# A change to a kernel

A Trainium2 kernel in raw Bass. Each change is traced through the code before it is run; then its result is given, and at the end why.

## The inputs

From the reference program:

~~~python
D_MODEL = 2048
BATCH = 1
SEQ = 512
DEPTH = 1
D_PLE = 256
RMS_EPS = 1e-6
POOL_WINDOWS = (2, 4, 8, 16)
N_POOL_GROUPS = 4
POOL_GROUP_DIM = 128
D_POOL = N_POOL_GROUPS * POOL_GROUP_DIM
N_HEADS = 12
QK_NOPE_DIM = 128
QK_ROPE_DIM = 64
QK_HEAD_DIM = QK_NOPE_DIM + QK_ROPE_DIM
V_HEAD_DIM = 128
Q_LORA_RANK = 512
KV_LORA_RANK = 512
D_ATTN = N_HEADS * V_HEAD_DIM
ROPE_THETA = 10000.0
Q_BLOCK = 128
D_MIX = D_POOL + D_ATTN
D_IN = D_POOL + Q_LORA_RANK + KV_LORA_RANK + QK_ROPE_DIM
PEER_HEADS = 8
PEER_N_KEYS = 128
PEER_N_EXPERTS = PEER_N_KEYS * PEER_N_KEYS
PEER_TOPK = 16
PEER_HALF_DIM = 128
PEER_QUERY_DIM = 2 * PEER_HALF_DIM
PEER_TOKEN_CHUNK = 128
PEER_V_SCALE = 0.5
kernel_name = "hymba_pool_mla_peer_block"
_drawn_inputs = setup_inputs
def setup_inputs(seed: int = 0) -> dict:
    key = jax.random.key(seed)
    ks = jax.random.split(key, 24)
    f32 = jnp.float32
    nrm = lambda k, shape, sc: jax.random.normal(k, shape, f32) * sc
    gain = lambda k, shape: 1.0 + 0.02 * jax.random.normal(k, shape, f32)
    L = DEPTH
    return {
        "x": jax.random.normal(ks[0], (BATCH, SEQ, D_MODEL), f32),
        "p": jax.random.normal(ks[1], (DEPTH, BATCH, SEQ, D_PLE), f32),
        "positions": jnp.broadcast_to(jnp.arange(SEQ, dtype=jnp.int32), (BATCH, SEQ)),
        "mix_norm_g": gain(ks[2], (L, D_MODEL)),
        "w_in": nrm(ks[3], (L, D_MODEL, D_IN), D_MODEL ** -0.5),
        "pool_w": nrm(ks[4], (L, N_POOL_GROUPS, POOL_GROUP_DIM, POOL_GROUP_DIM), POOL_GROUP_DIM ** -0.5),
        "pool_scale": gain(ks[5], (L, D_POOL)),
        "q_norm_g": gain(ks[6], (L, Q_LORA_RANK)),
        "w_uq": nrm(ks[7], (L, Q_LORA_RANK, N_HEADS * QK_HEAD_DIM), Q_LORA_RANK ** -0.5),
        "kv_norm_g": gain(ks[8], (L, KV_LORA_RANK)),
        "w_ukv": nrm(ks[9], (L, KV_LORA_RANK, N_HEADS * (QK_NOPE_DIM + V_HEAD_DIM)), KV_LORA_RANK ** -0.5),
        "w_o": nrm(ks[10], (L, D_MIX, D_MODEL), D_MIX ** -0.5),
        "ffn_norm_g": gain(ks[11], (L, D_MODEL)),
        "peer_wq": nrm(ks[12], (L, D_MODEL, PEER_HEADS * PEER_QUERY_DIM), D_MODEL ** -0.5),
        "peer_sub_keys": nrm(ks[13], (L, PEER_HEADS, 2, PEER_N_KEYS, PEER_HALF_DIM), PEER_HALF_DIM ** -0.5),
        "peer_u": nrm(ks[14], (L, PEER_N_EXPERTS, D_MODEL), D_MODEL ** -0.5),
        "peer_v": nrm(ks[15], (L, PEER_N_EXPERTS, D_MODEL), PEER_V_SCALE),
        "ple_norm_g": gain(ks[16], (L, D_MODEL)),
        "ple_w_gate": nrm(ks[17], (L, D_MODEL, D_MODEL), D_MODEL ** -0.5),
        "ple_w_proj": nrm(ks[18], (L, D_PLE, D_MODEL), D_PLE ** -0.5),
        "final_norm_g": gain(ks[19], (D_MODEL,)),
    }
def setup_inputs(seed=0):
    import zlib
    import numpy as np
    out = dict(_drawn_inputs(seed))
    spreads = {}
    factors = {'pool_scale': 18.488,
     'q_norm_g': 5.738,
     'kv_norm_g': 4.477,
     'ple_norm_g': 64.0,
     'final_norm_g': 8.472,
     'ffn_norm_g': 5.907}
    for name, (base, spread) in spreads.items():
        noise = np.random.default_rng([zlib.crc32(name.encode()), seed]).standard_normal(out[name].shape)
        drawn = base * np.exp(spread * noise) if base else spread * noise
        out[name] = __import__('jax').numpy.asarray(drawn.astype(out[name].dtype))
    for name, factor in factors.items():
        out[name] = (out[name] * factor).astype(out[name].dtype)
    return out
~~~

## The kernel

This version passes the check below. Parts that the changes do not touch are left out, as marked.

~~~python
from contextlib import ExitStack
import concourse.bass as bass
import numpy as np
from concourse import mybir
F32 = mybir.dt.float32
F32R = mybir.dt.float32r
BF16 = mybir.dt.bfloat16
U32 = mybir.dt.uint32
I32 = mybir.dt.int32
ALU = mybir.AluOpType
ACT = mybir.ActivationFunctionType
AX = mybir.AxisListType
P = 128
T = 512
D = 2048
DC = D // P
TC = T // P
# ... lines 18 to 23 left out
PH = 8
TOPK = 16
FULL = TOPK // 2
PAIRS_ALL = FULL * TOPK + TOPK - FULL
# ... lines 28 to 42 left out
U_WO = U_HEAD + HEADS
U_WQ = U_WO + DC
GROUP = 4
N_GROUPS = NK // GROUP
U_ALONE = U_WQ + 2 * PH + 2 * (PH - 1)
# ... lines 48 to 52 left out
U_PEER = U_WQ + 2 * PH + N_GROUPS
# ... lines 54 to 63 left out
TB = 32
N_TB = TW // TB
PUT_TB = P // TB
ONE_TB = N_TB - PUT_TB
OH = 8
# ... lines 69 to 75 stand in the diff
KEPT_GROUPS = N_GROUPS - 1
KEPT = {1: 6, 3: 7}
def build_block(nc, x_t, p_t, positions, gains, consts, rope_cols, pool_inv, w_in, pool_w, w_head, w_v,
                w_o, w_q, keys, u_t, u_rows, v_t, v, w_proj, w_gate, out_t):
    ctx = ExitStack()
    with ctx:
# ... lines 82 to 84 left out
        def at(name, offset, shape, dtype=F32):
            return nc.alloc_sbuf_tensor_at(name, shape, dtype, offset=base + offset)
        K = 1024
# ... lines 88 to 91 left out
        h_at, one, two, rest = 40 * K, 72 * K, 136 * K, 200 * K
# ... lines 93 to 100 left out
        ident = at("ident", rest, [P, P])
        iota = at("iota", rest + 512, [P, P])
        ones = at("ones", rest + K, [P, P])
        ident_b = at("ident_b", rest + K + 512, [P, P], BF16)
        mask_b = at("mask_b", rest + K + 768, [P, P], BF16)
        gain = at("gain", rest + 2 * K, [P, N_GAIN])
        rope_c = at("rope_c", rest + 2 * K + 320, [P, 3])
        p_inv = at("p_inv", rest + 2 * K + 352, [P, 4, 16])
        neg_max = at("neg_max", rest + 2 * K + 640, [P, TC])
        row_sum = at("row_sum", rest + 2 * K + 672, [P, TC])
        row_inv = at("row_inv", rest + 2 * K + 704, [P, TC])
        rinv = at("rinv", rest + 3 * K, [P, T])
        diag = at("diag", rest + 3 * K, [P, TC, P])
        table = at("table", rest + 5 * K, [P, T])
        acc = table
        x_rows = at("x_rows", rest + 7 * K, [P, D])
        zeros = x_rows
        expert = at("expert", rest + 15 * K, [P, PH, TOPK], U32)
        gate_rows = at("gate_rows", rest + 15 * K + 512, [P, ROWS])
        dots = at("dots", rest + 16 * K, [P, ROWS])
# ... lines 121 to 127 stand in the diff
        expert_b = at("expert_b", rest + 18 * K + 64, [P, ROWS_B], U32)
        gate_rows_b = at("gate_rows_b", rest + 18 * K + 256, [P, ROWS_B])
        dots_b = at("dots_b", rest + 18 * K + 448, [P, ROWS_B])
        mix_b = at("mix_b", rest + 18 * K + 640, [P, ROWS_B])
# ... lines 132 to 153 left out
        k_all = at("k_all", one, [P, 2 * PH, NK])
        q_f = [at(f"q_f{i}", one + (8 + 2 * i) * K, [P, T]) for i in range(2)]
        s_f = [at(f"s_f{i}", one + (12 + 2 * i) * K, [P, TC, NK]) for i in range(2)]
# ... lines 157 to 168 stand in the diff
        put_gate = at("put_gate", rest + 19 * K + 320, [P, PH, TOPK])
        t_v = [at(f"t_v{i}", one + 48 * K + 256 * i, [P, TC, TOPK]) for i in range(2)]
# ... lines 171 to 178 left out
        hk_ij = at("hk_ij", one, [P, N_OH, 2 * OH, RUN], BF16)
        hk_g = at("hk_g", one + 3584, [P, N_OH, 3 * OH, RUN], BF16)
        hk_gate = at("hk_gate", one + 8960, [P, N_OH * OH])
        one_ij = [at(f"one_ij{i}", one + 9856 + 4 * K * i, [P, 2 * OH, NK // RUN, RUN], BF16) for i in range(2)]
        one_g = [at(f"one_g{i}", one + 9856 + 8 * K + 6 * K * i, [P, 3 * OH, NK // RUN, RUN], BF16) for i in range(2)]
        iota_b = at("iota_b", one + 9856 + 20 * K, [P, NK // RUN, RUN], BF16)
# ... lines 185 to 201 left out
        early_row = [at(f"early_row{i}", (8 + 16 * i) * K, [P, D]) for i in range(2)]
        row = [at(f"row{i}", one + o, [P, D])
# ... lines 204 to 207 left out
        sq_h = [at(f"sq_h{i}", one + (52 + 2 * i) * K - 256, [P, T]) for i in range(2)]
# ... lines 209 to 213 left out
        def sem(name):
            return ctx.enter_context(nc.semaphore(name))
# ... lines 216 to 232 left out
        stat_sum, stat_var, stat_std, stat_inv = (sem(f"stat_{n}") for n in ("sum", "var", "std", "inv"))
# ... lines 234 to 265 left out
        acc_step = sem("acc_step")
        keys_in = sem("keys_in")
        q_ready = sem("q_ready")
        s_done = sem("s_done")
        s_ready = sem("s_ready")
# ... lines 271 to 277 left out
        zeros_made, zeros_stored = sem("zeros_made"), sem("zeros_stored")
# ... lines 279 to 290 left out
        e_scaled, e_gelu, e_gated, e_hi, e_ready = (
            sem(f"e_{n}") for n in ("scaled", "gelu", "gated", "hi", "ready"))
# ... lines 293 to 295 left out
        b_cleared = sem("b_cleared")
        stage_ready, stage_used = sem("stage_ready"), sem("stage_used")
# ... lines 298 to 303 stand in the diff
        p_in = sem("p_in")
        p_hi, p_ready = sem("p_hi"), sem("p_ready")
        x3_hi_ready, x3_ready, h3_sq = (sem(f"x3_{n}") for n in ("hi", "ready", "sq"))
# ... lines 307 to 314 left out
        ACC = DC + 1
# ... lines 316 to 319 left out
        def chunk(tensor, n):
# ... lines 321 to 333 stand in the diff
            return tuple(p for p in range(12) if p not in skipped)
# ... lines 335 to 349 stand in the diff
        assert first_place(G_DOT) == ALL_ROWS and first_place(N_GROUPS - 1) == 2 * ALL_ROWS
        assert first_a(N_GROUPS - 1) == ROWS and first_b(N_GROUPS - 1) == ROWS_B
        def kept(q, c):
            return q in KEPT and c == 3
        def adds_before(g):
            if isinstance(g, int) and g >= KEPT_GROUPS:
                return (16 - len(KEPT)) * KEPT_GROUPS + len(KEPT) + 16 * (g - KEPT_GROUPS)
            return (16 - len(KEPT)) * g
        def adds_until(g, q, c, keeping):
            left_out = keeping and not (isinstance(g, int) and g == KEPT_GROUPS - 1)
            return adds_before(g) + 4 * q + c + 1 - (sum(k < q for k in KEPT) if left_out else 0)
# ... lines 361 to 389 left out
        def _(sp):
# ... lines 391 to 432 left out
            for n in range(2, HEADS):
                load_unit(n + U_HEAD, head_w(n))
                if n - 2 < 2 * PUT_TB:
                    b, half = divmod(n - 2, 2)
                    sp.dma_start(g_dram[b, :, 64 * half:64 * half + 64, :],
                                 zeros[:, :].rearrange("p (i t) -> p i t", t=TB)).then_inc(zeros_stored, 16)
# ... lines 439 to 441 left out
            sp.wait_ge(weights_used, U_WQ)
# ... lines 443 to 452 left out
            def store_block(b, s):
                sp.wait_ge(g_out, (TB // OH) * 2 * (b + 1))
                if b == ONE_TB - 1:
                    sp.dma_start(g_dram[b + PUT_TB, :, 0:TOPK, :], g_blk[s][:, 0:TOPK, :]).then_inc(g_first, 16)
                else:
                    sp.dma_start(g_dram[b + PUT_TB], g_blk[s][:, :, :]).then_inc(g_stored[s], 16)
# ... lines 459 to 466 left out
            sp.wait_ge(gates_put, 16 * TOPK * PH)
# ... lines 468 to 484 left out
            def peer_group(g, par, first=False, last=False):
# ... lines 486 to 492 left out
                for q in range(4):
                    load_peer(g, 3 + q - (1 if last else 0), par, v_t, g * 4 + q, first=first)
                    if last and q == 1:
                        sp.wait_ge(row_done, 2 * ALL_ROWS)
# ... lines 497 to 518 left out
        def _(pe):
# ... lines 520 to 542 left out
            def unit_x2(u, slot, k, **more):
                unit(u, slot, bank[k][:, :], all_x1(x2_hi), all_x1(x2_lo), **more)
# ... lines 545 to 556 left out
            unit_x1(0, 0, 0, before=lambda b: pe.wait_ge(x1_ready, b + 1))
# ... lines 558 to 674 left out
            unit_x1(U_WO, U_WO % 2, 0, before=last_head)
            unit_x1(U_WO + 1, (U_WO + 1) % 2, 1)
            with pe.Fori(1, DC // 2) as i:
# ... lines 678 to 680 left out
            def key_scores(n, k):
                pe.wait_ge(q_ready, n + 1)
                for t in range(TC):
                    mm = pe.matmul(bank[2 + k][:, t * P:(t + 1) * P], q_f[k][:, t * P:(t + 1) * P],
                                   chunk(k_all, n), start=True, stop=True)
                mm.then_inc(s_done, 1)
            pe.wait_ge(h_ready, DC - 1)
            unit_x2(U_WQ, U_WQ % 2, 0, before=lambda b: pe.wait_ge(x2_ready, b + 1))
            pe.wait_ge(acc_step, ACC)
            pe.matmul(bank[7][:, :], ones[:, :], acc[:, :], start=True, stop=True).then_inc(stat_sum, 1)
            unit_x2(U_WQ + 1, (U_WQ + 1) % 2, 1)
            pe.wait_ge(keys_in, 16)
            key_scores(0, 0)
            def spill(n, k, u, slot, quarter_done=None):
# ... lines 695 to 712 stand in the diff
                for n in (2 * i, 2 * i + 1):
                    pe.wait_ge(stage_ready, n + 1)
                    for j in range(2):
# ... lines 716 to 721 stand in the diff
                    pe.wait_ge(g_out, (TB // OH) * 2 * ONE_TB)
                else:
                    pe.wait_ge(rows_out, 4 + i - 1)
# ... lines 725 to 727 left out
            def alone(e, quarter_done=None):
                spill(2 * (PH - 1) + e, e % 2, U_ALONE + e, (U_ALONE + e) % 2, quarter_done=quarter_done)
            def last_scores(quarter):
                if quarter == 1:
# ... lines 732 to 742 stand in the diff
            pe.wait_ge(stage_ready, 9)
            pe.matmul(bank[2][:, 2:4], stage[0][:, 0, :], ident[:, 0:2], start=True, stop=True).then_inc(col_made, 1)
            for e in range(3, 6):
                alone(e)
            pe.wait_ge(topk_step, PER_TOPK * PH)
            pe.wait_ge(s_ready, 2 * PH)
# ... lines 749 to 816 left out
            def free_bank(g, q, c, keeping, first):
                before = [k for k in range(q) if not (keeping and kept(k, c))]
                if before:
                    pe.wait_ge(v_added, adds_until(g, before[-1], c, keeping))
# ... lines 821 to 824 left out
            def second_product(g, par, q, u, slot, first=False, keeping=True, ends=False):
# ... lines 826 to 829 left out
                for c in range(4):
                    holds = keeping and kept(q, c)
                    if holds and first:
                        pe.wait_ge(rows_out, 8)
# ... lines 834 to 841 left out
            def peer_group(g, par, first=False, last=False, ends=False):
                keeping = not last
                for k, scaled in enumerate((g * GROUP, g * GROUP + 1, g * GROUP + 3)[:2 if last else 3]):
# ... lines 845 to 849 left out
                    if last:
                        if k == 0:
                            pe.wait_ge(row_done, 2 * ALL_ROWS)
# ... lines 853 to 887 left out
            unit_x2(U_GATE, U_GATE % 2, 0, before=lambda b: pe.wait_ge(x3_ready, b + 1))
            pe.wait_ge(dve_proj_out, DC // 2)
            pe.wait_ge(acc_step, 2 * ACC)
            pe.matmul(bank[7][:, :], ones[:, :], acc[:, :], start=True, stop=True).then_inc(stat_sum, 1)
# ... lines 892 to 901 left out
            def sums_ahead(quarter):
                if quarter == 2:
                    pe.wait_ge(acc_step, 3 * ACC - 1)
# ... lines 905 to 916 left out
        def _(act):
            def hi(u, slot, halves=(0, 1), n=8, ahead=0):
                slot = place(u, slot)
                for s in halves:
                    act.wait_ge(raw_loaded[s], 16 * u + (16 - 16 * ahead))
                    if s == 0 and not (isinstance(u, int) and u < 2):
                        act.wait_ge(weights_used, u - 1)
                    act.activation(w_hi[slot][:, 8 * s:8 * s + n, :], raw[s][:, 0:n, :], ACT.Copy)\
                       .then_inc(hi_ready, 1)
# ... lines 926 to 1036 left out
            def residual_out(n, k):
# ... lines 1038 to 1043 left out
                if not isinstance(n, int):
                    alone()
                    act.wait_ge(acc_step, n)
# ... lines 1047 to 1049 left out
            with act.Fori(1, DC // 2) as i:
                for k in range(2):
                    residual_out(2 * i + k, k)
            def score_out(n, k):
                act.wait_ge(s_done, n + 1)
                act.activation(s_f[k][:, :, :].rearrange("p t n -> p (t n)"), bank[2 + k][:, :], ACT.Copy)\
                   .then_inc(s_ready, 1)
            def gates(hd):
                act.wait_ge(gate_in, hd + 1)
                act.activation(b_exp[:, :, :], b_exp[:, :, :], ACT.Exp).then_inc(gate_exp, 1)
            def spill(n, k, u):
                if not isinstance(n, int) or n >= 1:
                    alone()
                    act.wait_ge(spill_stored, 16 * n)
                act.wait_ge(weights_used, u + 1)
                act.activation(h_out[:, :], bank[4 + k][:, 0:TW], ACT.Copy).then_inc(spill_out, 1)
                act.wait_ge(spill_out, n + 1)
                act.dma_start(h_dram[n], h_out[:, :]).then_inc(spill_stored, 16)
            hi(U_WQ + 1, (U_WQ + 1) % 2)
# ... lines 1069 to 1089 stand in the diff
                for j in range(2):
                    c = 2 * n + j
                    ins = act.activation(stage[n % 4][:, j, :], h[:, c, T - P:T], ACT.Copy,
                                         scale=gain[:, c + G_FFN - C_GAIN:c + G_FFN - C_GAIN + 1])
                ins.then_inc(stage_ready, 1)
# ... lines 1095 to 1120 stand in the diff
                    act.activation(stage[0][:, 0, SHARE * TK:P], rinv[:, TD:TD + P - SHARE * TK], ACT.Copy)\
                       .then_inc(stage_ready, 1)
                if e == 5:
                    def spread(i):
                        return bank[i][:, P:TW].rearrange("p (q t) -> p q t", t=OH).unsqueeze(3)\
                            .to_broadcast([P, N_OH, OH, RUN])
# ... lines 1127 to 1132 left out
                    act.wait_ge(topk_step, PER_TOPK * PH)
                    hi(U_ALONE + PLAIN - 1, (U_ALONE + PLAIN - 1) % 2, halves=(0,))
                    act.wait_ge(b_cleared, 2)
                    for q in range(SHARE):
                        if q == 2:
                            hi(U_ALONE + PLAIN - 1, (U_ALONE + PLAIN - 1) % 2, halves=(1,))
# ... lines 1139 to 1163 left out
            def hi_half(e, half):
                hi(U_ALONE + e, (U_ALONE + e) % 2, halves=(half,))
# ... lines 1166 to 1171 stand in the diff
                b, e = divmod(q, TB // OH)
                if e == 0:
# ... lines 1174 to 1187 left out
            for b in range(ONE_TB - 2, ONE_TB):
                act.activation(g_tile[0][:, b + PUT_TB, :, :], g_blk[b % 2][:, 0:GROUP, :], ACT.Copy).then_inc(g_copied, 1)
            def rows_evict_b(i):
# ... lines 1191 to 1194 left out
                act.activation(x_rows_b[:, 4 * P * i:4 * P * (i + 1)], bank[6 + i % 2][:, :], ACT.Copy).then_inc(rows_out, 1)
# ... lines 1196 to 1204 left out
            def third_hi(c):
# ... lines 1206 to 1209 left out
                if c >= 2:
                    act.wait_ge(acc_step, ACC + c)
                act.activation(sq_h[c % 2][:, :], h[:, c, :], ACT.Square).then_inc(h3_sq, 1)
            def peer_group(g, par, first=False, last=False):
                p = g * GROUP + 1
                def between(k, j, a):
                    hi_peer(g, k, par, halves=(0,), first=first)
                    gelu(j)
# ... lines 1218 to 1224 stand in the diff
                    act.wait_ge(g_done, 2 * (TB // OH) * ONE_TB)
                    gelu(0)
# ... lines 1227 to 1248 left out
                for q in range(4):
                    if last and q == 3:
                        hi(U_PROJ, U_PROJ % 2, ahead=N_AHEAD)
                    elif last:
                        hi_peer(g, 3 + q, par)
                    elif q and not (first and q == 3):
                        hi_peer(g, 4 + q, par, first=first)
                    elif q:
                        hi_peer(1, 0, 1)
                    if last and q == 1:
                        act.wait_ge(p_in, 16)
# ... lines 1260 to 1266 stand in the diff
            peer_group(0, 0, first=True)
            peer_group(1, 1)
            with act.Fori(1, G_DOT // 2) as g2:
                peer_group(2 * g2, 0)
                peer_group(2 * g2 + 1, 1)
            peer_group(G_DOT - 1, 0)
            act.wait_ge(row_done, ALL_ROWS)
            act.activation(mix[:, :], dots[:, :], ACT.Gelu_apprx_tanh, scale=rinv_col[:, 0:1]).then_inc(dots_gelu, 1)
            act.activation(mix_b[:, :], dots_b[:, :], ACT.Gelu_apprx_tanh, scale=rinv_col[:, 2:3]).then_inc(dots_gelu, 1)
            peer_group(G_DOT, 1)
            with act.Fori(G_DOT // 2 + 1, N_GROUPS // 2 - 1) as g2:
# ... lines 1278 to 1281 left out
            for n in range(0, DC, 2):
                if n == 8:
                    hi(U_GATE, U_GATE % 2, ahead=N_AHEAD)
                act.wait_ge(proj_done, n + 1 - n // 8)
                act.activation(proj[:, n, :], bank[n % 8][:, :], ACT.Copy).then_inc(act_proj_out, 1)
            hi(U_GATE + 1, (U_GATE + 1) % 2, ahead=N_AHEAD)
            std(4, rinv)
            def gate_out(n, k, more=True):
                if more:
                    hi(n + U_GATE + 1, (U_GATE + 1 + k) % 2, ahead=N_AHEAD)
# ... lines 1292 to 1309 left out
        def _(dve):
# ... lines 1311 to 1327 left out
            def inverse(k, buf, n):
                dve.wait_ge(stat_sum, k + 1)
                dve.tensor_scalar(buf[:, :], bank[7][:, :], 1.0 / n, EPS, ALU.mult, ALU.add).then_inc(stat_var, 1)
# ... lines 1331 to 1362 left out
            for i in range(1, 4):
                dve.wait_ge(x_added, 3 + i)
                dve.tensor_tensor(x_acc[0][:, :], x_acc[0][:, :], x_acc[i][:, :], ALU.add).then_inc(x_added, 1)
# ... lines 1366 to 1481 left out
            def acc_clear():
                dve.memset(acc[:, :], 0.0).then_inc(acc_step, 1)
            def acc_add(a, n, b, squares):
                dve.wait_ge(squares, n + 1)
                dve.wait_ge(acc_step, ACC * a + n + 1)
                dve.tensor_tensor(acc[:, :], acc[:, :], bank[b][:, :], ALU.add).then_inc(acc_step, 1)
            acc_clear()
            dve.wait_ge(x_again, 64)
            with dve.Fori(0, DC // 2) as i:
                for k in range(2):
# ... lines 1492 to 1494 left out
                    dve.tensor_tensor(chunk(h, n), bank[k][:, :], chunk(h, n), ALU.add).then_inc(h_ready, 1)
# ... lines 1496 to 1514 left out
            def query_out(n, k, u):
                dve.wait_ge(weights_used, u + 1)
                dve.tensor_tensor(q_f[k][:, :], bank[k][:, :], rinv[:, :], ALU.mult).then_inc(q_ready, 1)
# ... lines 1518 to 1547 left out
            def keys_and_gates(step, hd, between=lambda: None):
# ... lines 1549 to 1584 left out
                for p in range(2):
                    dve.tensor_reduce(chosen(p), picked[p][:, :, :].rearrange("p (t k) m -> p t k m", t=TC),
                                      AX.X, ALU.add)
# ... lines 1588 to 1591 left out
                dve.scalar_tensor_tensor(of_head(expert), i_of[:, TCD, :], float(NK), j_of[:, TCD, :], ALU.mult, ALU.add)
                dve.scalar_tensor_tensor(of_head(expert_c), i_of[:, TCD - 1, :], float(NK), j_of[:, TCD - 1, :],
                                         ALU.mult, ALU.add)
                dve.scalar_tensor_tensor(pair_e[:, 0, :], j_of[:, 0, :], float(NK * TB),
                                         rope_c[:, 2:3].to_broadcast([P, TOPK]), ALU.mult, ALU.add)
                step(dve.tensor_scalar(pair_e[:, 1, :], i_of[:, 0, :], float(TB), None, ALU.mult))
                step(dve.tensor_tensor(of_head(cell), pair_e[:, 0, :], pair_e[:, 1, :], ALU.add))
            lo(U_WQ + 1, (U_WQ + 1) % 2)
            inverse(3, rinv, D)
            dve.tensor_copy(ranks[:, :], iota[:, 0:TOPK]).then_inc(consts_done, 1)
            dve.wait_ge(consts_done, 5)
            query_out(0, 0, U_WQ)
            lo(U_WQ + 2, U_WQ % 2)
            query_out(1, 1, U_WQ + 1)
            def lo_half(u, slot, half):
# ... lines 1607 to 1613 stand in the diff
                lo(u + 2, even, halves=(1,))
                query_out(2 * i, 0, u)
                half_topk(step, 2 * i - 1, 1)
# ... lines 1617 to 1640 stand in the diff
            def row_mix(k, b, loads, before, part_b=False):
                to = row_acc_b if part_b else row_acc
                dve.wait_ge(row_in[b], 16 * loads)
                dve.wait_ge(row_done, before)
                if isinstance(k, int) and k == 0:
                    dve.tensor_scalar(to[:, :], row[b][:, :], column(mix_b if part_b else mix, k), None, ALU.mult)\
                       .then_inc(row_done, 1)
# ... lines 1648 to 1656 stand in the diff
                    return hk_g[:, :, OH * part:OH * (part + 1), 0]
                gates_left = hk_gate[:, :].rearrange("p (q t) -> p q t", t=OH)
                dve.wait_ge(hk_ready, 2)
                for part in range(2):
                    dve.tensor_tensor(gates_left, gates_left, first_of(part), ALU.subtract).then_inc(hk_split, 1)
                    dve.wait_ge(hk_split, 2 * part + 1)
                    dve.tensor_copy(hk_g[:, :, OH * (part + 1):OH * (part + 2), :],
                                    gates_left.unsqueeze(3).to_broadcast([P, N_OH, OH, RUN])).then_inc(hk_split, 1)
                    dve.wait_ge(hk_split, 2 * part + 2)
            def one_hots(q, s):
                runs = [P, OH, NK // RUN, RUN]
                both = [P, 2 * OH, NK // RUN, RUN]
# ... lines 1669 to 1682 left out
            lo(U_ALONE + 7, (U_ALONE + 7) % 2, halves=(0,))
# ... lines 1684 to 1690 stand in the diff
                for i in range(GATE_UNITS):
                    for half in range(2):
                        if min(begun(i) + 1 + half, N_OH - 1) == q:
# ... lines 1694 to 1700 stand in the diff
                if m == GROUP - 1:
# ... lines 1702 to 1707 left out
            def gate(j, m, par, n):
                dve.wait_ge(e_gelu, j + 1)
                dve.wait_ge(g_in[par], 16 * n + 16)
                if isinstance(j, int) and j <= GROUP:
# ... lines 1712 to 1718 left out
            def add_acc(i):
                dve.wait_ge(acc_turned, i + 1)
                hc = h[:, 4 * i:4 * i + 4, T - P:T]
                dve.tensor_tensor(hc, bank[6 + i % 2][:, :].rearrange("p (c k) -> p c k", k=P), hc, ALU.add)\
# ... lines 1723 to 1729 left out
            def peer_group(g, g2, par, first=False, last=False, rows=lambda position: None):
# ... lines 1731 to 1781 left out
                def add_v(q, c):
# ... lines 1783 to 1790 left out
                    dve.tensor_tensor(hc, out[:, 0:TD], hc, ALU.add).then_inc(v_added, 1)
                for q in range(4):
# ... lines 1793 to 1814 left out
                    elif q == 2:
                        rows(9)
                    elif q == 1:
                        rows(7)
                    elif q == 3:
# ... lines 1820 to 1830 left out
            def third_lo(c):
                dve.wait_ge(x3_hi_ready, c + 1)
# ... lines 1833 to 1838 stand in the diff
                        return
# ... lines 1840 to 1844 left out
                return row_at
# ... lines 1846 to 1857 stand in the diff
                    n = first_place(g) + a_places(g)[s]
                    if g == G_DOT and s == 0:
                        dve.wait_ge(dots_gelu, 2)
# ... lines 1861 to 1870 stand in the diff
                peer_group(g, g // 2, g % 2, rows=dots_of(g))
            for g in range(G_DOT, N_GROUPS - 1):
# ... lines 1873 to 1881 left out
            for c in range(6, DC):
                third_lo(c)
                if c in (9, 11, 13):
                    proj_out(c - 8)
                if c == 8:
                    lo(U_PROJ + 1, (U_PROJ + 1) % 2)
            proj_out(7)
            lo(U_GATE, U_GATE % 2)
            for n in range(9, DC, 2):
                proj_out(n)
            lo(U_GATE + 1, (U_GATE + 1) % 2)
            inverse(4, rinv, D)
            acc_clear()
            def gate_out(n, k, more=True):
# ... lines 1896 to 1902 left out
                dve.tensor_tensor(chunk(h, n), chunk(h, n), g_mul[:, :], ALU.add).then_inc(h_end, 1)
                if not isinstance(n, int) or n < DC - 1:
                    acc_add(2, n, 2 + k, end_sq)
            gate_out(0, 0, more=False)
            with dve.Fori(0, (DC - 2) // 2) as i:
# ... lines 1908 to 1910 left out
            dve.tensor_scalar(neg_max[:, :], bank[6][:, 0:2 * TC:2], 1.0 / D, EPS, ALU.mult, ALU.add)
            gate_out(DC - 1, 1, more=False)
            dve.wait_ge(h_end, DC)
            dve.tensor_tensor(sq_h[0][:, :], h[:, DC - 1, :], h[:, DC - 1, :], ALU.mult).then_inc(end_sq, 1)
# ... lines 1915 to 1928 left out
        def _(pool):
# ... lines 1930 to 1935 left out
            for g, w in enumerate(WINDOWS):
# ... lines 1937 to 1940 left out
                for e in range(g + 1):
                    s = 2 ** e
                    win_do(pool.tensor_tensor(win[i][:, s:T], src[:, s:T], src[:, 0:T - s], ALU.add))
# ... lines 1944 to 1954 left out
            with pool.Fori(1, HEADS // 2) as i:
# ... lines 1956 to 1958 left out
            def put_gate_of(hd, k):
# ... lines 1960 to 1963 left out
                pool.indirect_dma_start(g_dram.rearrange("b j i t -> (b j i t)").unsqueeze(1),
                                        bass.IndirectOffsetOnAxis(ap=cell[:, hd, k:k + 1], axis=0),
# ... lines 1966 to 1976 stand in the diff
                if before >= 0:
                    pool.wait_ge(row_done, before + 1)
                if index is None:
                    index, table = expert[:, n // TOPK, n % TOPK:n % TOPK + 1], u_rows
                pool.indirect_dma_start(into[:, :], None, table, bass.IndirectOffsetOnAxis(ap=index, axis=0))\
                    .then_inc(row_in[b], 16)
            def load_group(g, table, start=0):
                for n in range(start, group_rows(g)):
                    if n in a_places(g):
                        k = first_a(g) + a_places(g).index(n)
                        index = expert[:, k // TOPK, k % TOPK:k % TOPK + 1]
                    else:
                        k = first_b(g) + b_places(g).index(n)
# ... lines 1990 to 2014 stand in the diff
            pool.wait_ge(expert_b_in, 16 * 2 * SHARE)
            pool.wait_ge(raw_loaded[1], 16 * (peer_unit(0, 3) + 1))
            for g in range(G_DOT):
# ... lines 2018 to 2027 stand in the diff
    return np.asarray(g).reshape(-1, P).T
# ... lines 2029 to 2043 left out
def kernel(x, p, positions, mix_norm_g, w_in, pool_w, pool_scale, q_norm_g, w_uq, kv_norm_g, w_ukv, w_o,
# ... lines 2045 to 2083 left out
    got = run_bass_kernel_spmd(nc, [{f"in_{n}": v for n, v in arrays.items()}], core_ids=[0])
    return got.results[0]["out_t"].transpose(2, 1, 0).reshape(1, T, D)
~~~

## The check

Each version is built for the chip and then run in the instruction-level simulator with its race detector on. The run must end, and the outputs must be finite and agree with the reference within bounds. A version can fail by a data race, a semaphore race, a deadlock, NaN or inf, wrong values, a read of memory that it has not written, or a refusal by the build. The simulator fills memory that was never written with NaN and refuses most reads of bytes that still belong to an earlier tile.

## Change 1, to the kernel above

~~~diff
--- before.py
+++ after.py
@@ -69,7 +69,9 @@
 N_OH = ONE_TB * TB // OH
 RUN = 4
 ROWS = HK
+TOP = 7
 EARLY = 8
+FRONT = TOP + EARLY
 ROWS_B = -(-HK // SHARE)
 ALL_ROWS = ROWS + ROWS_B
 G_DOT = 15
@@ -121,7 +123,7 @@
         mix = at("mix", rest + 16 * K + 512, [P, ROWS])
         ident_r = at("ident_r", rest + 17 * K, [P, P], F32R)
         rinv_col = at("rinv_col", rest + 17 * K + 512, [P, 4])
-        stage = [at("stage0", rest + 16 * K, [P, 2, P]), at("stage1", one + 60 * K + 512, [P, 2, P]),
+        stage = [at("stage0", one + 57 * K, [P, 2, P]), at("stage1", one + 60 * K + 512, [P, 2, P]),
                  at("stage2", one + 55 * K, [P, 2, P]), at("stage3", one + 56 * K, [P, 2, P])]
         fold = at("fold", rest + 2 * K + 736, [P, TK])
         expert_c = at("expert_c", rest + 17 * K + 576, [P, PH, TOPK], U32)
@@ -157,12 +159,13 @@
         s_cut = at("s_cut", one + 16 * K, [P, TC, NK])
         carrier = at("carrier", one + 54 * K, [P, 1])
         cand = at("cand", one + 18 * K, [P, TC, PAIRS_ALL])
-        cand_cut = at("cand_cut", one + 22 * K, [P, TC, PAIRS_ALL])
+        cand_cut = at("cand_cut", one + 18 * K + 2304, [P, TC, PAIRS_ALL])
         low_over = at("low_over", one + 51 * K + 512, [P, TC * TOPK], U32)
-        pick = [at(f"pick{i}", one + (26 + 2 * i) * K, [P, TC * TOPK, TOPK], BF16) for i in range(2)]
-        picked = [at(f"picked{i}", one + (30 + 2 * i) * K, [P, TC * TOPK, TOPK], BF16) for i in range(2)]
-        pos_b = at("pos_b", one + 34 * K, [P, 2, TC * TOPK, RUN], BF16)
-        ranks = at("ranks", one + 35 * K, [P, TOPK], BF16)
+        pick = [at(f"pick{i}", one + (23 + 2 * i) * K, [P, TC * TOPK, TOPK], BF16) for i in range(2)]
+        picked = [at(f"picked{i}", one + (27 + 2 * i) * K, [P, TC * TOPK, TOPK], BF16) for i in range(2)]
+        pos_b = at("pos_b", one + 31 * K, [P, 2, TC * TOPK, RUN], BF16)
+        ranks = at("ranks", one + 32 * K, [P, TOPK], BF16)
+        top_row = at("top_row", one + 33 * K, [P, D])
         sel = [at(f"sel{i}", one + (42 + 2 * i) * K, [P, TC, PH, TOPK]) for i in range(3)]
         pair_e = at("pair_e", one + 59 * K, [P, 2, TOPK])
         cell = at("cell", rest + 18 * K + 832, [P, PH, TOPK], U32)
@@ -298,6 +301,7 @@
         stage_b_ready, stage_b_used = sem("stage_b_ready"), sem("stage_b_used")
         rows_out, col_made = sem("rows_out"), sem("col_made")
         row_in = [sem(f"row_in{i}") for i in range(4)]
+        top_row_in = sem("top_row_in")
         row_done = sem("row_done")
         dots_gelu, mix_ready = sem("dots_gelu"), sem("mix_ready")
         acc_turned, acc_added = sem("acc_turned"), sem("acc_added")
@@ -321,13 +325,17 @@
             if isinstance(n, int):
                 return tensor[:, n, :]
             return tensor[:, bass.ds(n, 1), :].rearrange("p a t -> p (a t)")
+        def row_slot(k):
+            return (k - TOP) % 2 if k < FRONT else (k - FRONT) % 4
         def row_loads(k):
-            return k // 2 + 1 if k < EARLY else (k - EARLY) // 4 + 1 + (EARLY // 2 if k % 4 < 2 else 0)
+            if k < FRONT:
+                return (k - TOP) // 2 + 1
+            return (k - FRONT) // 4 + 1 + (EARLY // 2 if row_slot(k) < 2 else 0)
         def group_rows(g):
             if g < 2:
                 return (3, 11)[g]
             if g < G_DOT:
-                return 12 if g % 2 == 0 and g < 14 else 11
+                return 10 if g == 8 else 11
             return 10 if g % 3 == 1 else 11
         def row_positions(g):
             skipped = {3: (0, 1, 2, 3, 4, 5, 7, 9, 11), 10: (9, 11), 11: (11,), 12: ()}[group_rows(g)]
@@ -335,15 +343,15 @@
         def b_places(g):
             if g < 2:
                 return ((), (8, 9, 10))[g]
-            if group_rows(g) == 10:
+            if g >= G_DOT and group_rows(g) == 10:
                 return 5, 8
             return (2, 4, 7, 10) if g == 2 else (3, 6, 9)
         def a_places(g):
             return tuple(n for n in range(group_rows(g)) if n not in b_places(g))
         def first_place(g):
-            return EARLY + sum(group_rows(j) for j in range(g))
+            return FRONT + sum(group_rows(j) for j in range(g))
         def first_a(g):
-            since, k = (0, EARLY) if g < G_DOT else (G_DOT, 0)
+            since, k = (0, FRONT) if g < G_DOT else (G_DOT, 0)
             return k + sum(len(a_places(j)) for j in range(since, g))
         def first_b(g):
             return sum(len(b_places(j)) for j in range(0 if g < G_DOT else G_DOT, g))
@@ -695,18 +703,6 @@
                 if not isinstance(n, int) or n >= 2:
                     pe.wait_ge(spill_out, n - 1)
                 unit_dense(u, slot, 4 + k, quarter_done=quarter_done)
-            def query_head(hd):
-                for k in range(2):
-                    n = 2 * hd + k
-                    pe.wait_ge(q_ready, n - 1)
-                    unit_x2(4 * hd + U_WQ - 2 + 2 * k, U_WQ % 2, k)
-                    if not isinstance(n, int) or n > 2:
-                        pe.wait_ge(s_ready, n - 2)
-                    key_scores(n - 1, (k + 1) % 2)
-                    spill(n - 2, k, 4 * hd + U_WQ - 1 + 2 * k, (U_WQ + 1) % 2)
-            query_head(1)
-            with pe.Fori(2, PH) as hd:
-                query_head(hd)
             def sparse_rows(i):
                 if i >= 2:
                     pe.wait_ge(rows_out, i - 1)
@@ -716,6 +712,21 @@
                         k = 2 * (n - 2 * i) + j
                         mm = pe.transpose(bank[6 + i % 2][:, k * P:(k + 1) * P], stage[n % 4][:, j, :], ident[:, :])
                     mm.then_inc(stage_used, 1)
+            def query_head(hd, turning=False):
+                for k in range(2):
+                    n = 2 * hd + k
+                    pe.wait_ge(q_ready, n - 1)
+                    unit_x2(4 * hd + U_WQ - 2 + 2 * k, U_WQ % 2, k)
+                    if not isinstance(n, int) or n > 2:
+                        pe.wait_ge(s_ready, n - 2)
+                    key_scores(n - 1, (k + 1) % 2)
+                    spill(n - 2, k, 4 * hd + U_WQ - 1 + 2 * k, (U_WQ + 1) % 2)
+                    if turning:
+                        sparse_rows(2 * k)
+                        sparse_rows(2 * k + 1)
+            query_head(1, turning=True)
+            with pe.Fori(2, PH) as hd:
+                query_head(hd)
             def sparse_rows_b(i):
                 pe.wait_ge(stage_b_ready, i + 1)
                 if i < 2:
@@ -732,11 +743,7 @@
                     pe.wait_ge(s_ready, 2 * PH - 2)
                     key_scores(2 * PH - 1, 1)
             alone(0, quarter_done=last_scores)
-            sparse_rows(0)
-            sparse_rows(1)
             alone(1)
-            sparse_rows(2)
-            sparse_rows(3)
             alone(2)
             pe.wait_ge(s_ready, 2 * PH - 1)
             pe.matmul(bank[2][:, 0:2], rinv[:, T - P:T], ident[:, 0:2], start=True, stop=True)
@@ -1069,21 +1076,6 @@
             std(3, rinv)
             hi(U_WQ + 2, U_WQ % 2)
             score_out(0, 0)
-            def choice(i):
-                u = 4 * i + U_WQ - 2
-                hi(u + 1, (U_WQ + 1) % 2)
-                score_out(2 * i - 1, 1)
-                hi(u + 2, U_WQ % 2)
-                spill(2 * i - 2, 0, u + 1)
-                hi(u + 3, (U_WQ + 1) % 2)
-                score_out(2 * i, 0)
-                hi(u + 4, U_WQ % 2)
-                gates(i - 1)
-                spill(2 * i - 1, 1, u + 3)
-            choice(1)
-            with act.Fori(2, PH) as i:
-                choice(i)
-            score_out(2 * PH - 1, 1)
             def rows_stage(n):
                 if n >= 4:
                     act.wait_ge(stage_used, n - 3)
@@ -1095,26 +1087,41 @@
             def rows_evict(i):
                 act.wait_ge(stage_used, 2 * i + 2)
                 act.activation(x_rows[:, 4 * P * i:4 * P * (i + 1)], bank[6 + i % 2][:, :], ACT.Copy).then_inc(rows_out, 1)
-            act.wait_ge(zeros_stored, 16 * 2 * PUT_TB)
-            for n in range(4):
-                rows_stage(n)
+            def choice(i, turning=False):
+                u = 4 * i + U_WQ - 2
+                hi(u + 1, (U_WQ + 1) % 2)
+                score_out(2 * i - 1, 1)
+                if turning:
+                    act.wait_ge(zeros_stored, 16 * 2 * PUT_TB)
+                    for n in range(4):
+                        rows_stage(n)
+                hi(u + 2, U_WQ % 2)
+                spill(2 * i - 2, 0, u + 1)
+                if turning:
+                    rows_evict(0)
+                    rows_evict(1)
+                    for n in range(4, 8):
+                        rows_stage(n)
+                hi(u + 3, (U_WQ + 1) % 2)
+                score_out(2 * i, 0)
+                hi(u + 4, U_WQ % 2)
+                gates(i - 1)
+                spill(2 * i - 1, 1, u + 3)
+                if turning:
+                    rows_evict(2)
+                    rows_evict(3)
+            choice(1, turning=True)
+            with act.Fori(2, PH) as i:
+                choice(i)
+            score_out(2 * PH - 1, 1)
             for e in range(PLAIN):
                 if e != PLAIN - 2:
                     hi(U_ALONE + e + 1, (U_ALONE + e + 1) % 2)
-                if e == 1:
-                    rows_stage(6)
-                    rows_stage(7)
                 if e == 3:
                     act.wait_ge(col_made, 1)
                     act.activation(rinv_col[:, :], bank[2][:, 0:4], ACT.Copy).then_inc(col_made, 1)
                     gates(PH - 1)
                 spill(2 * (PH - 1) + e, e % 2, U_ALONE + e)
-                if e < 2:
-                    rows_evict(2 * e)
-                    rows_evict(2 * e + 1)
-                if e == 0:
-                    rows_stage(4)
-                    rows_stage(5)
                 if e == 1:
                     act.activation(stage[0][:, 0, 0:SHARE * TK].rearrange("p (q t) -> p q t", t=TK),
                                    rinv[:, TD:TD + TK].unsqueeze(1).to_broadcast([P, SHARE, TK]), ACT.Copy)
@@ -1166,6 +1173,8 @@
             def spill_alone(e):
                 spill(2 * (PH - 1) + e, e % 2, U_ALONE + e)
             def g_free(b):
+                if b == 0:
+                    act.wait_ge(row_done, TOP)
                 if b >= 2:
                     act.wait_ge(g_stored[b % 2], 16 * (b // 2))
             def gate_set(q):
@@ -1218,7 +1227,7 @@
                     hi_peer(g, k, par, halves=(1,), first=first)
                     gated_hi(j, a)
                 if first:
-                    act.wait_ge(row_done, EARLY)
+                    act.wait_ge(row_done, FRONT)
                     hi_peer(g, 1, par, first=True)
                     act.wait_ge(g_stored[1], 16 * (ONE_TB // 2))
                     rows_stage_b(1)
@@ -1260,7 +1269,7 @@
                         for c in range(2):
                             act.activation(pt_hi[:, c, :], pt[:, c, :], ACT.Copy).then_inc(p_hi, 1)
                     if last and q:
-                        for c in range(4 * q - 4, 4 * q if q < 3 else DC):
+                        for c in range(2 * q - 2, 2 * q if q < 3 else DC):
                             third_hi(c)
                             if c == 11:
                                 hi(U_PROJ + 1, (U_PROJ + 1) % 2, ahead=N_AHEAD)
@@ -1607,7 +1616,15 @@
                 return lambda: lo(u, slot, halves=(half,))
             even, odd = U_WQ % 2, (U_WQ + 1) % 2
             lo(U_WQ + 3, odd)
-            with dve.Fori(1, PH) as i:
+            def column(tensor, k):
+                return tensor[:, k:k + 1] if isinstance(k, int) else tensor[:, bass.ds(k, 1)]
+            def top_dot(k):
+                if isinstance(k, int) and k == 0:
+                    dve.wait_ge(rows_out, 4)
+                dve.wait_ge(top_row_in, 16 * k + 16)
+                dve.scalar_tensor_tensor(top_row[:, :], top_row[:, :], 1.0, x_rows[:, :], ALU.mult, ALU.mult,
+                                         accum_out=column(dots, k)).then_inc(row_done, 1)
+            def choose_head(i):
                 u = 4 * i + U_WQ - 2
                 step, k = step_by_step(PER_TOPK * (i - 1))
                 half_topk(step, 2 * i - 2, 0, late=lo_half(u + 2, even, 0))
@@ -1617,24 +1634,29 @@
                 lo(u + 3, odd)
                 best_pairs(step, mid=lo_half(u + 4, even, 0), late=lo_half(u + 4, even, 1))
                 query_out(2 * i + 1, 1, u + 2)
+                if not isinstance(i, int):
+                    top_dot(i - 2)
                 keys_and_gates(step, i - 1, between=lo_half(u + 5, odd, 0))
                 lo(u + 5, odd, halves=(1,))
                 assert k[0] == PER_TOPK
+            choose_head(1)
+            dve.wait_ge(rows_out, 4)
+            with dve.Fori(2, PH) as i:
+                choose_head(i)
             step, k = step_by_step(PER_TOPK * (PH - 1))
             half_topk(step, 2 * PH - 2, 0, late=lo_half(U_ALONE + 2, even, 0))
             lo(U_ALONE + 2, even, halves=(1,))
             half_topk(step, 2 * PH - 1, 1)
             lo(U_ALONE + 3, odd)
             best_pairs(step, mid=lo_half(U_ALONE + 4, even, 0), late=lo_half(U_ALONE + 4, even, 1))
+            top_dot(TOP - 1)
             keys_and_gates(step, PH - 1, between=lo_half(U_ALONE + 5, odd, 0))
             assert k[0] == PER_TOPK
             lo(U_ALONE + 5, odd, halves=(1,))
             dve.tensor_copy(gate_rows[:, :], sel[2][:, TCD, :, :].rearrange("p h k -> p (h k)"))
-            def column(tensor, k):
-                return tensor[:, k:k + 1] if isinstance(k, int) else tensor[:, bass.ds(k, 1)]
             def row_dot(k, b, loads, part_b=False):
                 dve.wait_ge(row_in[b], 16 * loads)
-                got = early_row[b] if isinstance(k, int) and k < EARLY and not part_b else row[b]
+                got = early_row[b] if isinstance(k, int) and k < FRONT and not part_b else row[b]
                 dve.scalar_tensor_tensor(got[:, :], got[:, :], 1.0, (x_rows_b if part_b else x_rows)[:, :],
                                          ALU.mult, ALU.mult,
                                          accum_out=column(dots_b if part_b else dots, k)).then_inc(row_done, 1)
@@ -1648,9 +1670,11 @@
                     return
                 dve.scalar_tensor_tensor(to[:, :], row[b][:, :], column(mix_b if part_b else mix, k), to[:, :],
                                          ALU.mult, ALU.add).then_inc(row_done, 1)
-            dve.wait_ge(rows_out, 4)
+            def early_dot(e):
+                k = TOP + e
+                row_dot(k, row_slot(k), row_loads(k))
             for k in range(2):
-                row_dot(k, k % 2, row_loads(k))
+                early_dot(k)
                 lo(U_ALONE + 6, U_ALONE % 2, halves=(k,))
             def split_gates():
                 def first_of(part):
@@ -1684,7 +1708,7 @@
             one_hots(0, 0)
             lo(U_ALONE + 7, (U_ALONE + 7) % 2, halves=(1,))
             lo(U_ALONE + 8, U_ALONE % 2, halves=(0,))
-            row_dot(2, 0, row_loads(2))
+            early_dot(2)
             lo(U_ALONE + 8, U_ALONE % 2, halves=(1,))
             one_hots(1, 1)
             for q in range(N_OH):
@@ -1694,7 +1718,7 @@
                             lo_half_of(PLAIN + i + 1, half)
                 for k, at_set in ((3, 1), (4, 7), (5, 15), (6, N_OH - 2), (7, N_OH - 1)):
                     if at_set == q:
-                        row_dot(k, k % 2, row_loads(k))
+                        early_dot(k)
                 if q + 2 < N_OH:
                     one_hots(q + 2, q % 2)
             def scale(j, m, par, n, u=None, b=None):
@@ -1833,6 +1857,9 @@
                 dve.scalar_tensor_tensor(x2_lo[:, c, :], h[:, c, :],
                                          gain[:, G_PLE - C_GAIN + c:G_PLE - C_GAIN + c + 1],
                                          x2_hi[:, c, :].bitcast(F32), ALU.mult, ALU.subtract).then_inc(x3_ready, 1)
+                dve.wait_ge(h3_sq, c + 1)
+                dve.wait_ge(acc_step, ACC + c + 1)
+                dve.tensor_tensor(acc[:, :], acc[:, :], sq_h[c % 2][:, :], ALU.add).then_inc(acc_step, 1)
             def in_group(g, op_a, op_b):
                 def row_at(position):
                     if position not in row_positions(g):
@@ -1846,12 +1873,12 @@
             def dots_of(g):
                 def dot_a(s):
                     n = first_place(g) + a_places(g)[s]
-                    row_dot(first_a(g) + s, n % 4, row_loads(n))
+                    row_dot(first_a(g) + s, row_slot(n), row_loads(n))
                 def dot_b(s):
                     n = first_place(g) + b_places(g)[s]
                     if g == 1 and s == 0:
                         dve.wait_ge(rows_out, 8)
-                    row_dot(first_b(g) + s, n % 4, row_loads(n), part_b=True)
+                    row_dot(first_b(g) + s, row_slot(n), row_loads(n), part_b=True)
                 return in_group(g, dot_a, dot_b)
             def mixes_of(g):
                 def mix_a(s):
@@ -1861,10 +1888,10 @@
                         dve.tensor_tensor(mix_b[:, :], mix_b[:, :], gate_rows_b[:, :], ALU.mult)
                         dve.tensor_tensor(mix[:, :], mix[:, :], gate_rows[:, :], ALU.mult).then_inc(mix_ready, 1)
                         dve.wait_ge(mix_ready, 1)
-                    row_mix(first_a(g) + s, n % 4, row_loads(n), before=n)
+                    row_mix(first_a(g) + s, row_slot(n), row_loads(n), before=n)
                 def mix_b_(s):
                     n = first_place(g) + b_places(g)[s]
-                    row_mix(first_b(g) + s, n % 4, row_loads(n), before=n, part_b=True)
+                    row_mix(first_b(g) + s, row_slot(n), row_loads(n), before=n, part_b=True)
                 return in_group(g, mix_a, mix_b_)
             peer_group(0, 0, 0, first=True, rows=dots_of(0))
             for g in range(1, G_DOT):
@@ -1966,11 +1993,11 @@
                                         put_gate[:, hd, k:k + 1], None, compute_op=ALU.add)\
                     .then_inc(gates_put, 16)
             def load_row(n, index=None, table=None):
-                b = n % 2 if n < EARLY else n % 4
-                into = (early_row if n < EARLY else row)[b]
-                if n < EARLY:
-                    before = n - 2
-                elif n < EARLY + 4:
+                b = row_slot(n)
+                into = (early_row if n < FRONT else row)[b]
+                if n < FRONT:
+                    before = n - 2 if n >= TOP + 2 else -1
+                elif n < FRONT + 4:
                     before = -1
                 else:
                     before = n - 4
@@ -1990,25 +2017,33 @@
                         index = expert_b[:, k:k + 1]
                     load_row(first_place(g) + n, index, table)
             pool.wait_ge(zeros_stored, 16 * 2 * PUT_TB)
+            def load_top(k):
+                if k:
+                    pool.wait_ge(row_done, k)
+                pool.indirect_dma_start(top_row[:, :], None, u_rows,
+                                        bass.IndirectOffsetOnAxis(ap=expert[:, k // TOPK, k % TOPK:k % TOPK + 1], axis=0))\
+                    .then_inc(top_row_in, 16)
             for hd in range(PH - 1):
                 for k in range(TOPK):
                     put_gate_of(hd, k)
+                    if k == 0:
+                        load_top(hd)
                     if hd == PH - 2 and k == TOPK // 2:
                         pool.wait_ge(rows_out, 4)
                         pool.wait_ge(weights_used, U_SPARE)
-                        load_row(0)
+                        load_row(TOP)
                     if hd == PH - 2 and k == TOPK // 2 + 2:
-                        load_row(1)
+                        load_row(TOP + 1)
             for k in range(2, EARLY):
                 for j in range(2):
                     put_gate_of(PH - 1, 2 * k - 4 + j)
-                load_row(k)
+                load_row(TOP + k)
             for k in range(2 * EARLY - 4, TOPK):
                 put_gate_of(PH - 1, k)
-            pool.wait_ge(row_done, EARLY)
+            pool.wait_ge(row_done, FRONT)
             pool.wait_ge(g_done, 2 * (TB // OH) * ONE_TB)
             pool.wait_ge(g_in[0], 16)
-            for k in range(EARLY, EARLY + 2):
+            for k in range(FRONT, FRONT + 2):
                 load_row(k)
             for s in range(2):
                 pool.wait_ge(g_stored[s], 16 * ((ONE_TB + 1 - s) // 2))
@@ -2018,10 +2053,6 @@
                 load_group(g, u_rows, start=0 if g else 2)
             for g in range(G_DOT, N_GROUPS - 1):
                 load_group(g, v)
-            for c in range(DC):
-                pool.wait_ge(h3_sq, c + 1)
-                pool.wait_ge(acc_step, ACC + c + 1)
-                pool.tensor_tensor(acc[:, :], acc[:, :], sq_h[c % 2][:, :], ALU.add).then_inc(acc_step, 1)
 def _units(w, rows, cols):
     return np.ascontiguousarray(w.reshape(rows, P, cols, P).transpose(2, 1, 0, 3))
 def _columns(g):
~~~

### Trace

1. The hunks, in order.
- Constants: `TOP = 7`, `FRONT = 15`.
- `stage0` moves from `rest + 16K` to `one + 57K`. `cand_cut`, `pick`, `picked`, `pos_b` and `ranks` are packed lower. New `top_row` stands at `one + 33K`, with new semaphore `top_row_in`.
- `row_slot`, `row_loads`, `group_rows`, `b_places`, `first_place` and `first_a` are renumbered.
- PE: `sparse_rows` moves into `query_head(1, turning=True)`, banks 6 and 7.
- ACT: `rows_stage`/`rows_evict` move into `choice(1, turning=True)`; `g_free(0)` waits `row_done` 7; the first peer group waits `row_done` 15; the `third_hi` ranges become `2*q-2 .. 2*q`.
- DVE: `top_dot`, `choose_head`, `early_dot`; `third_lo` now also adds `sq_h` into `acc`.
- Pool: `load_top`, new `load_row` numbering, and the 16 `acc` additions are removed.

2. Space. `PAIRS_ALL` = 8*16+8 = 136, so `cand` is 4*136*4 = 2176 bytes, under the 2304 offset of `cand_cut`, which ends at 18K+4480, below 23K. `pick` and `picked` are 2048 bytes each: 23K to 31K. `pos_b` is 2*64*4*2 = 1024 bytes: 31K to 32K. `ranks` is 32 bytes. `top_row` is 8K: 33K to 41K, below `sel` at 42K. `stage0` fills 57K to 58K, between `stage3` (to 57K) and `pair_e` (59K). Other tenants stand in left-out lines. The printed ones do not overlap.

3. Row counts. HK = 128 and SHARE = 3 fit the assertions, giving ALL_ROWS = 128+43 = 171. New dots: 15+3+11 for the front, g0 and g1, then g2..g14 as 12*11+10 = 142, total 171. B rows: 3+4+12*3 = 43. A rows: 15+3+8+7+11*8+7 = 128. Mix phase: 16*11-5 = 171 rows. The four assertions hold.

4. Slots and loads. n=7 and 8 use slots 0 and 1, load 1; n=9 reuses slot 0, and the pool waits `row_done` >= 8, which is dot 7 done. n=14 is load 4 of slot 1. n=15: slot 0, load 0+1+4 = 5. n=17: slot 2, load 1. n=19 waits `row_done` >= 16, so dot 15 is done. Closed by `before = n - 4`.

5. Could `top_dot` starve or race? `load_top(hd)` follows `put_gate_of(hd, 0)`, hence follows head hd, finished in `choose_head(hd+1)`. `top_dot(0)` is in `choose_head(2)`, `top_dot(5)` in `choose_head(7)`, `top_dot(6)` after the loop. The next load overwrites `top_row` only after `pool.wait_ge(row_done, k)`. The dot waits `top_row_in` at 16k+16, a full DMA count with one load in flight. Both tensor inputs are SBUF from partition 0. `x_rows` is covered by `dve.wait_ge(rows_out, 4)` before the Fori. This closes.

6. Could the moved transposes deadlock? PE, head 1, k=0: units U_WQ+2 and U_WQ+3, then `sparse_rows(0)` and `(1)`, needing `stage_ready` 4. ACT stages n=0..3 without a `stage_used` wait, before `hi(U_WQ+4)`. ACT's `spill(0, 0, U_WQ+3)` waits for unit U_WQ+3, which PE finishes before its transposes. `rows_evict(0)` and `(1)` need `stage_used` 2 and 4. k=1: `sparse_rows(2)` needs `rows_out` 1 and `stage_ready` 6, both posted before `hi(U_WQ+5)`. `rows_evict(3)` gives `rows_out` 4 before DVE needs it. Bank 7's statistic was read by DVE before `query_out`, and PE has waited on `q_ready`. No cycle here.

7. The zeros alias `x_rows`: ACT waits `zeros_stored` at `16 * 2 * PUT_TB` before staging and evicts afterwards. Dots columns written early no longer meet `stage0`, since it moved. Closed.

8. The moved accumulation. ACC = 17. After the second `acc_clear`, `acc_step` is ACC+1. Addition c waits for `ACC + c + 1` and raises it to ACC+c+2. The additions are now inside DVE's `third_lo(c)`. ACT's `third_hi(c)` holds `if c >= 2: act.wait_ge(acc_step, ACC + c)`, so it needs additions 0..c-2, that is `third_lo(c-2)`. Does DVE's own order ever stand before an addition that ACT needs?

9. First trips. ACT at q=1 does c=0 and 1, no such wait. At q=2 it does c=2 (ACC+2, needs `third_lo(0)`) and c=3 (ACC+3, needs `third_lo(1)`). At q=3 it does c=4..15. DVE's calls for c=0..5 are in left-out lines of `peer_group`; the final loop starts at `range(6, DC)`. The weight halves ACT owes the last v units precede these waits, since `hi_peer(g, 3 + q, par)` stands first in each q. Nothing printed closes a cycle here.

10. Middle trips, q=3 on ACT against DVE's final loop. DVE: `third_lo(6)`, `(7)`, `(8)`, then `if c == 8: lo(U_PROJ + 1, ...)`, and only then c=9. ACT: `third_hi(8)` waits ACC+8 (addition 6), `third_hi(9)` waits ACC+9 (addition 7), `third_hi(10)` waits ACC+10 (addition 8). These pass, and addition 8 leaves `acc_step` at ACC+10. `third_hi(11)` then waits for ACC+11, which is addition 9, in `third_lo(9)`.

11. Where is the high half of U_PROJ+1 made? On ACT: `if c == 11: hi(U_PROJ + 1, ...)`, after `third_hi(11)` in the same loop. `lo` forms the remainder of the raw weights against that high half, so it must wait for `hi_ready` of the unit; its body is left out, but no other source of that half exists. The earlier `hi(U_PROJ, ...)` at q=3 makes the other unit. DVE therefore waits in `lo(U_PROJ + 1)` for ACT to pass c=11, while ACT waits at c=11 for DVE to reach c=9. The Trainium skill's VectorE and ScalarE pages give each engine one in-order queue, so neither can skip ahead.

12. Could another engine supply the increment? The removed pool loop (`for c in range(DC)` with the `acc` addition) was the independent producer: it needed only `h3_sq` and its own count, so ACT could reach c=11 while DVE stood in `lo`. With it gone, the only increment from ACC+10 to ACC+11 is in `third_lo(9)`. The cycle is closed and depends on no timing.

13. `third_lo`'s own new waits are otherwise sound: for c=8, `h3_sq` 9 comes from `third_hi(8)`, and `sq_h[0]` is rewritten by c=10 only after addition 8. No data race shows.

14. Weighing: renumbering, top rows and early transposes close on printed lines; left-out tenants of 33K..41K and 57K remain a small unknown. The certain fault is the ACT/DVE cycle at c=11 against c=8 in the last part. Forecast: the run stops with DVE in `lo(U_PROJ + 1)` and ACT waiting on `acc_step`, a deadlock.

Verdict before the run: it deadlocks (chance of passing: 4 in 100).

### Result

The version deadlocked.

~~~text
DeadlockException: Deadlock detected!
simulate(): machine quiescent with 9 timeline(s) still parked — deadlock:
  Core 0: ACT waits for DVE, DVE waits for ACT.
  The program has branches, so an instruction said to be still to come may never run.
  Core 0: ACT is stuck at I-9302 (Activation, kernel.py:1221): acc_step (Sem160) is 27 and must be >= 28. DVE I-14423 (TensorTensor, kernel.py:1862) would add 1, but comes 4 instructions after I-14416, where DVE is stuck; 10 more instructions would add to it.
  Core 0: DVE is stuck at I-14416 (TensorTensor, kernel.py:1324): hi_ready (Sem104) is 634 and must be >= 635. ACT I-9305 (Activation, kernel.py:931) would add 1, but comes 2 instructions after I-9302, where ACT is stuck; 9 more instructions would add to it.
  Core 0: PL is stuck at I-16494 (EventSemaphore, just after kernel.py:2008): barrier_Pool_Activation_PE_DVE_SP_gather (Sem96) is 0 and must be >= 4. ACT I-16485 (Drain, just after kernel.py:1317) would add 1, but comes 61 instructions after I-9302, where ACT is stuck; 3 more instructions would add to it.
  Core 0: PE is stuck at I-7202 (EventSemaphore, just before kernel.py:529): lo_ready (Sem105) is 634 and must be >= 635. DVE I-14416 (TensorTensor, kernel.py:1324) would add 1, but DVE is stuck at it; 9 more instructions would add to it.
~~~

## Trying a fix

Steps 10 to 12 found this fault. ACT's `third_hi(11)` holds `acc_step` 27 and needs 28, which is ACC+11, from `third_lo(9)`. DVE needs `hi_ready` 635 in `lo(U_PROJ + 1)` at c=8. Making that high half after `third_hi(10)` breaks the cycle and leaves DVE's order alone.

~~~diff
--- before.py
+++ after.py
@@ -1272,5 +1272,5 @@
                         for c in range(2 * q - 2, 2 * q if q < 3 else DC):
                             third_hi(c)
-                            if c == 11:
+                            if c == 10:
                                 hi(U_PROJ + 1, (U_PROJ + 1) % 2, ahead=N_AHEAD)
             peer_group(0, 0, first=True)
~~~

`third_hi(10)` needs only ACC+10, posted by `third_lo(8)` before DVE enters `lo(U_PROJ + 1)`. Those additions follow the last v additions, so the wait of `hi` for `weights_used` should already be met. Later c find their additions, since DVE is then free. The moved `hi` keeps its own waits, so no new race is expected. The remaining risk is a fault after the old stop, such as wrong values from the renumbered rows, whose counts close in the trace. Chance of passing: 90 in 100.

The patched version passed the check.

The pass confirms the cure in the simulator; the patched version was not run on a chip. The patch gives up no part of the change, only `third_hi(11)` standing before `hi(U_PROJ + 1)`. "Those additions follow the last v additions" rests on left-out lines, as DVE's last `peer_group` call is not printed. By the printed waits, moving DVE's `lo` to c = 9 would also break the cycle; no run tested that.

## Why change 1 failed

What decides is queue order: a wait holds back everything later on its engine. The Trainium skill's PSUM page states that ScalarE and VectorE queues are strict FIFO. Before the change, Pool's own `for c in range(DC)` loop did the additions, so they did not depend on DVE passing `lo`. A chip would hang too, since these are real semaphore waits that no timing satisfies.

The trace in hindsight. The forecast was right, by the true cause; steps 10 to 12 decided it. Step 9 is false in "since `hi_peer(g, 3 + q, par)` stands first in each q": at q = 3 of the last group the code runs `hi(U_PROJ, ...)` first. Step 2 is false, read literally, in "The printed ones do not overlap": by address `one_g` and `iota_b` share bytes with tenants among `cand`, `cand_cut`, `pick` and `picked`, so those are kept apart by time, not by place; this has no part in the failure. Step 11 is off in its source in "The Trainium skill's VectorE and ScalarE pages give each engine one in-order queue": the rule is taken from the PSUM and TensorE pages, which state it for both engines. Step 11 inferred the wait in `lo` from a left-out body; the message settles it. For c = 0 to 5, left open in step 9, the failing run already settles the order, since it got past them. The doubt about unseen tenants is settled by the pass of the patched version, for the simulator only.

To carry over. When an accumulation moves from an independent engine into another's ordered stream, list each wait on its count, and check that the stream does not first wait, directly or through another engine, for something the waiting engine issues later.
